# A change to a kernel

A Trainium2 kernel in raw Bass. Each change is traced through the code before it is run; then its result is given, and at the end why.

## The inputs

From the reference program:

~~~python
D_MODEL = 1024
BATCH = 1
SEQ = 1024
DEPTH = 2
DEC_BATCH = 8
DEC_SEQ = 4
PAST_LEN = 4096
PAGE_SIZE = 128
N_A_LAYERS = DEPTH // 2
N_B_LAYERS = DEPTH - N_A_LAYERS
MLSTM_HEADS = 8
MLSTM_DV = D_MODEL // MLSTM_HEADS
MLSTM_DQK = MLSTM_DV // 2
MLSTM_CHUNK = 64
MLSTM_IN = 2 * MLSTM_HEADS * MLSTM_DQK + 2 * MLSTM_HEADS * MLSTM_DV + 2 * MLSTM_HEADS
ATTN_HEAD_DIM = 64
ATTN_Q_HEADS = D_MODEL // ATTN_HEAD_DIM
ATTN_KV_HEADS = 4
ATTN_GROUP = ATTN_Q_HEADS // ATTN_KV_HEADS
WINDOW = 128
N_BUCKETS = 32
MAX_EXACT = N_BUCKETS // 2
MAX_DISTANCE = 128
D_FF = 4 * D_MODEL
EPS = 1e-6
kernel_name = "yoco_mlstm_swa_sink_hybrid_step"
F32 = jnp.float32
_drawn_inputs = setup_inputs
def setup_inputs(seed: int = 0) -> dict:
    key = jax.random.key(seed)
    ks = jax.random.split(key, 24)
    nrm = jax.random.normal
    H, DK, DV = MLSTM_HEADS, MLSTM_DQK, MLSTM_DV
    HQD = ATTN_Q_HEADS * ATTN_HEAD_DIM
    return {
        "x_prompt": nrm(ks[0], (BATCH, SEQ, D_MODEL), F32),
        "x_sample": nrm(ks[1], (DEC_BATCH, DEC_SEQ, D_MODEL), F32),
        "state_C": 0.3 * nrm(ks[2], (N_A_LAYERS, DEC_BATCH, H, DK, DV), F32),
        "state_n": 0.3 * nrm(ks[3], (N_A_LAYERS, DEC_BATCH, H, DK), F32),
        "state_m": 0.5 * nrm(ks[4], (N_A_LAYERS, DEC_BATCH, H), F32),
        "cache_k": nrm(ks[5], (DEC_BATCH, WINDOW, ATTN_KV_HEADS, ATTN_HEAD_DIM), F32),
        "cache_v": nrm(ks[6], (DEC_BATCH, WINDOW, ATTN_KV_HEADS, ATTN_HEAD_DIM), F32),
        "norm_mix": 1.0 + 0.02 * nrm(ks[7], (DEPTH, D_MODEL), F32),
        "norm_ffn": 1.0 + 0.02 * nrm(ks[8], (DEPTH, D_MODEL), F32),
        "w_mlstm_in": nrm(ks[9], (N_A_LAYERS, D_MODEL, MLSTM_IN), F32) * D_MODEL ** -0.5,
        "b_igate": 0.1 * nrm(ks[10], (N_A_LAYERS, H), F32),
        "b_fgate": jnp.linspace(3.0, 6.0, H, dtype=F32)[None, :] + 0.1 * nrm(ks[11], (N_A_LAYERS, H), F32),
        "mlstm_norm": 1.0 + 0.02 * nrm(ks[12], (N_A_LAYERS, H * DV), F32),
        "w_mlstm_out": nrm(ks[13], (N_A_LAYERS, H * DV, D_MODEL), F32) * (H * DV) ** -0.5,
        "kv_norm": 1.0 + 0.02 * nrm(ks[14], (D_MODEL,), F32),
        "w_kv": nrm(ks[15], (D_MODEL, 2 * ATTN_KV_HEADS * ATTN_HEAD_DIM), F32) * D_MODEL ** -0.5,
        "w_q": nrm(ks[16], (N_B_LAYERS, D_MODEL, HQD), F32) * D_MODEL ** -0.5,
        "attn_sinks": 0.5 * nrm(ks[17], (N_B_LAYERS, ATTN_Q_HEADS), F32),
        "w_attn_out": nrm(ks[18], (N_B_LAYERS, HQD, D_MODEL), F32) * HQD ** -0.5,
        "rel_bias": 0.5 * nrm(ks[19], (N_BUCKETS, ATTN_Q_HEADS), F32),
        "w_up": nrm(ks[20], (DEPTH, D_MODEL, D_FF), F32) * D_MODEL ** -0.5,
        "w_down": nrm(ks[21], (DEPTH, D_FF, D_MODEL), F32) * D_FF ** -0.5,
        "final_norm": 1.0 + 0.02 * nrm(ks[22], (D_MODEL,), F32),
    }
def setup_inputs(seed=0):
    import zlib
    import numpy as np
    out = dict(_drawn_inputs(seed))
    spreads = {}
    factors = {'mlstm_norm': 5.324,
     'kv_norm': 22.695,
     'attn_sinks': 35.569,
     'final_norm': 22.609,
     'norm_ffn': 4.111}
    for name, (base, spread) in spreads.items():
        noise = np.random.default_rng([zlib.crc32(name.encode()), seed]).standard_normal(out[name].shape)
        drawn = base * np.exp(spread * noise) if base else spread * noise
        out[name] = __import__('jax').numpy.asarray(drawn.astype(out[name].dtype))
    for name, factor in factors.items():
        out[name] = (out[name] * factor).astype(out[name].dtype)
    return out
~~~

## The kernel

This version passes the check below. Parts that the changes do not touch are left out, as marked.

~~~python
from contextlib import ExitStack
import concourse.bass as bass
from concourse import mybir
F32 = mybir.dt.float32
F32R = mybir.dt.float32r
ALU = mybir.AluOpType
ACT = mybir.ActivationFunctionType
AX_X = mybir.AxisListType.X
P = 128
D = 1024
SEQ = 1024
DEC_B, DEC_S = 8, 4
SAMP = DEC_B * DEC_S
TOK = SEQ + SAMP
KD = D // P
TB = 3
TN = TOK // TB
HEADS, DK, DV = 8, 64, 128
NPAIR = HEADS // 2
LC = 128
NCH = SEQ // LC
NT = NCH + 1
NEND = NCH + DEC_B
QH, KVH, HD = 16, 4, 64
WIN = 128
FF = 4096
EPS = 1e-6
NEG = -1e30
BAND = 3 * WIN
SKEY = WIN + SAMP
S_PAIR = 1
NF = FF // (2 * P)
S_MLP0 = S_PAIR + 8 * NPAIR
S_KV = S_MLP0 + 4 * NF
S_MLP1 = S_KV + 20
MIX0, FFN0, KV, MIX1, FFN1, FINAL, HEAD = range(7)
IN_ORDER = (2, 3, 1, 0)
def slab_order():
    order = [("in", 0, c) for c in IN_ORDER]
    for pr in range(NPAIR):
        order += [("in", pr, 4), ("in", pr, 5)]
        if pr > 0:
            order += [("out", pr - 1, 0), ("out", pr - 1, 1)]
        if pr + 1 < NPAIR:
            order += [("in", pr + 1, c) for c in IN_ORDER]
    return order + [("out", NPAIR - 1, 0), ("out", NPAIR - 1, 1)]
SLABS = slab_order()
FIRST = [sum(1 if kind == "in" else 4 for kind, _, _ in SLABS[:p]) for p in range(len(SLABS) + 1)]
PLACE = {slab: p for p, slab in enumerate(SLABS)}
STEPS = 30
PERIOD = [8 * PLACE["in", pr, 4] for pr in range(NPAIR)] + [8 * PLACE["out", NPAIR - 1, 0]]
def evacuated(slab):
    return TB * FIRST[PLACE[slab] + 1]
HELD = 6
PIECES = [slice(0, 3 * LC), slice(3 * LC, 6 * LC), slice(6 * LC, SEQ), slice(SEQ, TOK)]
def window(pr, step):
    lo, n = PERIOD[pr], PERIOD[pr + 1] - PERIOD[pr] - (HELD if pr == NPAIR - 1 else 0)
    return range(lo + n * step // STEPS, lo + n * (step + 1) // STEPS)
ATT = ([("kv", c) for c in (2, 3, 0, 1)] + [("q", n) for n in range(6)] + [("out", c) for c in range(4)] +
       [("q", 6), ("q", 7)] + [("out", 4 + c) for c in range(4)])
AFIRST = [sum(2 if kind == "out" else 1 for kind, _ in ATT[:p]) for p in range(len(ATT) + 1)]
APLACE = {slab: p for p, slab in enumerate(ATT)}
BLK0 = TB * FIRST[len(SLABS)]
UNITS = (QH // 2) * NCH
SAMPLE_AT = (23, 55)
def att_window(u):
    def place(u):
        if u < 30:
            return 43 + u
        if u < 32:
            return 72
        if u < 37:
            return min(80, 72 + 2 * (u - 31))
        if u < 43:
            return min(112, 80 + (16 * (u - 36) + 2) // 3)
        if u < 47:
            return 112 + 2 * (u - 42)
        if u < 54:
            return 120 + (8 * (u - 46)) // 7
        return 128 + max(0, u - 63)
    return range(place(u - 1), place(u))
LAST = [slice(0, 3 * P), slice(3 * P, 6 * P), slice(6 * P, TOK)]
PASSES = [(LAST[0], (0,)), (LAST[0], (1,)), (LAST[1], (0, 1)), (LAST[2], (0, 1))]
def q_place(n):
    return APLACE["q", n]
class At:
    def __init__(self, const, index=None, per=0):
        self.const, self.index, self.per = const, index, per
    def __add__(self, n):
        return At(self.const + n, self.index, self.per)
    def half(self):
        return At(self.const // 2, self.index, self.per // 2)
    def times(self, n):
        return At(self.const * n, self.index, self.per * n)
    @property
    def value(self):
        assert self.const > 0
        return self.place
    @property
    def place(self):
        return self.const if self.index is None else self.index * self.per + self.const
    @property
    def parity(self):
        return self.const % 2
class Links:
    def __init__(self):
        self.n, self.index, self.per = 0, None, 0
    @property
    def next(self):
        self.n += 1
        return self.n if self.index is None else self.index * self.per + self.n
    def enter(self, index, per):
        self.index, self.per, self.start = index, per, self.n
    def leave(self, trips):
        assert self.n - self.start == self.per, (self.n - self.start, self.per)
        self.n, self.index = self.start + self.per * trips, None
HN = TOK // 2
QN = HN // 2
FIRST_H, SECOND_H = slice(0, HN), slice(HN, TOK)
EVEN, ODD = slice(0, KD, 2), slice(1, KD, 2)
PLAIN = 2
FILLS = (0, 1, 3, 2, 4, 5, 6)
POS = {j: i + 1 for i, j in enumerate(FILLS)}
UP_SLOT = (2, 3, 0, 1, 2, 3, 0)
LAYER_FILLS, LAYER_ROWS, LAYER_UPS = 11 * NF - 10, 8 * NF, NF - PLAIN
GROUP = {0: 0, 4: 0, 1: 4, 2: 2, 5: 2, 3: 6, 6: 6}
STEPS_OF = {"U2": 1, "U3": 2, "C11": 3, "U4": 4, "C22": 5, "C21": 6, "C12": 7}
T_AT = {(name, j): 4 * i + j + 1 for i, name in enumerate(("T1", "T3", "T2", "T4")) for j in range(4)}
def plain(s):
    return s if s < S_KV else s - 4 * NF
def static(f, n):
    return f.index is None and f.const == n
def is_plain(f):
# ... lines 134 to 160 left out
def build(nc, io):
    with ExitStack() as ctx:
# ... lines 163 to 265 left out
                return t_ops[name]
            rows, v = {"B11": (EVEN, FIRST_H), "B21": (ODD, FIRST_H), "B22": (ODD, SECOND_H), "T4": (EVEN, SECOND_H)}[name]
            return x_hi[:, rows, v], x_lo[:, rows, v]
        phase = ExitStack()
        o_hi = sb("o_hi", [P, 4, TOK], F32R, where=phase)
        o_lo = sb("o_lo", [P, 4, TOK], F32R, where=phase)
        k_t = sb("k_t", [P, 2, TOK], where=phase)
        v_tok = sb("v_tok", [P, NT, KVH * HD], where=phase)
        bias = sb("bias", [P, 8, 2 * WIN], where=phase)
        q_t = sb("q_t", [P, 2, TOK], where=phase)
        q_m = sb("q_m", [P, DEC_B, SAMP], where=phase)
        kp_t = sb("kp_t", [P, DEC_B, P], where=phase)
        k_new = kp_t[:, 0:4].rearrange("p b n -> p (b n)").rearrange("p (i n) -> p i n", i=2)
        k_past, v_past = (x[:, 0:DEC_B * P].rearrange("p (b n) -> p b n", b=DEC_B) for x in (act_a, act_b))
        sp_t = act_a[:, 0:2 * P].rearrange("p (a n) -> p a n", a=2)
        sp_new = act_a[0:SAMP, 2 * P:4 * P].rearrange("p (a n) -> p a n", a=2)
        prob = sb("prob", [P, 3, 2, 2 * WIN + 2], where=phase)
        prob_t = sb("prob_t", [P, 2, 4, P], where=phase)
        stat = sb("stat", [P, 3, 6], where=phase)
        s_stat = sb("s_stat", [P, 6], where=phase)
        sinks = sb("sinks", [P, QH], where=phase)
        sink_rows = sb("sink_rows", [P, 1], where=phase)
        s_bias = sb("s_bias", [P, 2, SKEY], where=phase)
        s_prob = sb("s_prob", [P, 2, SKEY + 1], where=phase)
        phase.close()
        phase = ExitStack()
        y_out = sb("y_out", [P, 4, D], where=phase)
        sb("above_y_out", [P, 2 * 4 * HN - 4 * D], where=phase)
        wl_hi = sb("wl_hi", [P, 4, 1024], F32R, where=phase)
        wl_lo = sb("wl_lo", [P, 4, 1024], F32R, where=phase)
        phase.close()
        acc = ctx.enter_context(nc.psum_tensor("acc", [P, 8, 512], F32))
        band_d = io["band"]
        band_copies = nc.dram_tensor("band_copies", (QH, P, BAND), F32, kind="Internal").ap()
        def gate_group():
            return acc[:, 0:TB, 0:TN]
        def sum_banks(no):
            return (6, 7) if no in (0, 2) else (3, 7)
        def halves(layer, j):
            g = (GROUP[j] + 4 * layer) % 8
            return acc[:, g:g + 2, 0:QN]
        def row_banks(layer, k):
            g = (4 * (k % 2) + 4 * layer) % 8
            return acc[:, g:g + TB, 0:TN]
        def blocks(ap, t=TB):
            return ap.rearrange("p (t n) -> p t n", t=t)
        z_of = (act_a[:], act_b[:])
        def w_slot(w, q, k):
            return w[:, q // 2, 512 * (q % 2):512 * (q % 2) + 512].rearrange("p (k m) -> p k m", k=k)
        def raw(s, k):
            return w_raw[:, s.parity].rearrange("p (k m) -> p k m", k=k)
        def up_source(s, j):
            if j in (1, 2, 6):
                return s_tmp[:]
            return raw(s if j in (3, 5) else s + 1, 8)[:, ODD if j in (4, 5) else EVEN]
        def down_source(s, c):
            return raw(s + c // 2, 2)[:, :, 256 * (c % 2):256 * (c % 2) + 256]
        def cols(t):
            return slice(t * P, t * P + (P if t < NCH else SAMP))
        def size(t):
            return P if t < NCH else SAMP
        def block_of(g):
            return acc[:, 4 + g % 4, 0:TN]
        def att_block(g):
            bank = g % 4 if g >= BLK0 + 4 * TB else (g - BLK0) % 6
            return acc[:, bank, 0:TN]
        def sample_bank(gp):
            g = BLK0 + TB * AFIRST[q_place(4 if gp == 0 else 7)] + TB
            return g % 4, g - TB
        def span(b):
            return slice(TN * b, TN * b + TN)
        ident_in = sem("ident_in")
        const_in = sem("const_in")
        x_loaded = [sem(f"x_loaded{i}") for i in range(2)]
        w_loaded = [sem(f"w_loaded{i}") for i in range(2)]
        gate_in = sem("gate_in")
        hi_split = sem("hi_split")
        lo_split = sem("lo_split")
        gate_ready = sem("gate_ready")
        gate_taken = sem("gate_taken")
        x_final = sem("x_final")
        xh_ready = sem("xh_ready")
        xl_ready = sem("xl_ready")
        tile_squared = sem("tile_squared")
        tile_summed = sem("tile_summed")
        chunk_squared = sem("chunk_squared")
        chunk_summed = sem("chunk_summed")
        ssq_ready = sem("ssq_ready")
        ssum_ready = sem("ssum_ready")
        ssum_taken = sem("ssum_taken")
        ms_ready = sem("ms_ready")
        rstd_ready = sem("rstd_ready")
        xt_ready = sem("xt_ready")
        xt_taken = sem("xt_taken")
        small_ready = sem("small_ready")
        small_taken = sem("small_taken")
        band_out = sem("band_out")
        dve_done = sem("dve_done")
        act_done = sem("act_done")
        pool_done = sem("pool_done")
        gate_arg = sem("gate_arg")
        gate_fun = sem("gate_fun")
        quads_ready = sem("quads_ready")
        tok_ready = sem("tok_ready")
        tok_taken = sem("tok_taken")
        m_out = sem("m_out")
        sig_done = sem("sig_done")
        blk_ready = sem("blk_ready")
        blk_taken = sem("blk_taken")
        pair_go = sem("pair_go")
        dec_arg = sem("dec_arg")
        dec_ready = sem("dec_ready")
        c_loaded = sem("c_loaded")
        p1_ready = sem("p1_ready")
        sc_ready = sem("sc_ready")
        v_ready = sem("v_ready")
        d_ready = sem("d_ready")
        e_ready = sem("e_ready")
        a_ready = sem("a_ready")
        p2_ready = sem("p2_ready")
        i_ready = sem("i_ready")
        p3_ready = sem("p3_ready")
        c_ready = sem("c_ready")
        nd_ready = sem("nd_ready")
        sq_ready = sem("sq_ready")
        rs_ready = sem("rs_ready")
        hn_ready = sem("hn_ready")
        p4_ready = sem("p4_ready")
        ht_taken = sem("ht_taken")
# ... lines 395 to 440 left out
        o_taken = sem("o_taken")
# ... lines 442 to 462 left out
        def _(sp):
            def load_slab(s, srcs):
# ... lines 465 to 467 left out
                elif s.const > 1:
# ... lines 469 to 538 left out
            def mlp_loads(layer):
# ... lines 540 to 544 left out
                def up(f, s):
                    for i in range(2):
# ... lines 547 to 549 left out
                        elif static(f, 1):
# ... lines 551 to 553 left out
                def down(f, s):
                    src = down_w[bass.ds(f.times(2 * P).place, 2 * P), :].rearrange("(k p) m -> p k m", p=P)
                    for i in range(2):
                        if static(f, 0):
                            used = up_fills(layer, At(1)) + (1 + i)
                        elif not static(f, NF - 1):
# ... lines 560 to 614 left out
            for p, (kind, n) in enumerate(ATT):
# ... lines 616 to 618 left out
                elif kind == "q":
# ... lines 620 to 655 left out
        def _(act):
# ... lines 657 to 664 left out
            def square(norm, k):
# ... lines 666 to 669 left out
                elif m + k > 0:
                    act.wait_ge(chunk_summed, (KD - 1) * m + max(k - 1, 0))
                nc.scalar.activation((act_a, act_b)[k % 2][:], x_res[:, k], ACT.Square).then_inc(chunk_squared, 1)
            def prepare(no, norm, k):
# ... lines 674 to 676 left out
                elif norm == MIX1:
                    act.wait_ge(blk_ready, BLK0 + TB * 4)
# ... lines 679 to 692 left out
            def plain_high(layer, f, s, i):
                if static(f, 0):
                    act.wait_ge(blk_ready, (TB * FIRST[len(SLABS) - 1 + i], BLK0 + TB * AFIRST[len(ATT) - 1 + i])[layer])
# ... lines 696 to 700 left out
            def up_high(layer, f, s, j):
# ... lines 702 to 704 left out
                elif static(f, 2):
# ... lines 706 to 713 left out
            def down_high(layer, f, s, c):
                if static(f, 0):
                    act.wait_ge(tile_done, 4 * layer + 3 + c // 2)
                elif static(f, NF - 1):
# ... lines 718 to 812 left out
            def dense(chunks):
                for i in chunks:
# ... lines 815 to 822 left out
                    if k == 1 and p > 0 and SLABS[p - 1][0] == "in" and SLABS[p - 1][2] >= 4:
                        _, pr, c = SLABS[p - 1]
                        act.wait_ge(blk_taken, TB * FIRST[p])
# ... lines 826 to 902 left out
            def mlp(layer):
# ... lines 904 to 937 left out
                def down(f, s):
# ... lines 939 to 946 left out
                    elif static(f, NF - 1):
# ... lines 948 to 961 left out
            def att_dense(chunks):
                for i in chunks:
                    p, k = divmod(i, 8)
                    if k == 0:
                        if p > 0:
                            act.wait_ge(blk_ready, BLK0 + TB * AFIRST[p])
                        if p + 1 < len(ATT):
                            split(At(S_KV + p + 1))
                        else:
                            plain_high(1, At(0), At(S_MLP1), 0)
# ... lines 972 to 985 left out
            def o_high(n, v, done):
                if n == 4:
                    act.wait_ge(blk_ready, BLK0 + TB * AFIRST[APLACE["out", 3] + 1])
                act.wait_ge(o_taken, done)
# ... lines 990 to 1004 left out
            att_dense(range(1))
            root(2)
            att_dense(range(1, 32))
            for k in range(KD):
                prepare(3, MIX1, k)
            att_dense(range(32, 42))
            for u in range(UNITS + 3):
                if u < UNITS:
                    exps(u)
                att_dense(att_window(u))
                if 1 <= u <= UNITS:
                    copy_t(u - 1)
                if u >= 10 and u % 8 == 2 and u < UNITS + 2:
                    n = (u - 10) // 8
                    o_high(n, slice(0, SEQ), 8 * n + 8)
                if u == UNITS:
                    o_high(7, slice(0, 6 * P), UNITS - 2)
                if u == UNITS + 2:
                    o_high(7, slice(6 * P, SEQ), UNITS)
                for gp in range(2):
                    sample(gp, u - SAMPLE_AT[gp])
            for c in range(4):
                att_dense(range(8 * APLACE["out", 4 + c] + (3 if c == 0 else 0), 8 * APLACE["out", 4 + c] + 8))
# ... lines 1028 to 1031 left out
        def _(pool):
# ... lines 1033 to 1102 left out
            for u in range(UNITS):
# ... lines 1104 to 1124 left out
        def _(dve):
# ... lines 1126 to 1351 left out
            def dense(chunks):
                for i in chunks:
# ... lines 1354 to 1357 left out
                    elif k == 3:
                        plain_low(0, At(0), At(S_MLP0), 0)
                    if kind == "in" and k == 7:
                        dst = pair[pr % 2][:, c]
                        for b in range(TB):
# ... lines 1363 to 1370 left out
                            x.then_inc(blk_taken, 1)
                    if kind == "out" and k % 2 == 1:
                        row, out = 4 * c + k // 2, FIRST[p] + k // 2
                        for b in range(TB):
                            g = TB * out + b
                            dve.wait_ge(blk_ready, g + 1)
                            V.tensor_tensor(x_res[:, row, span(b)], x_res[:, row, span(b)], block_of(g), ALU.add
                                            ).then_inc(blk_taken, 1)
                        if pr == NPAIR - 1:
                            dve.wait_ge(blk_taken, TB * (out + 1))
# ... lines 1381 to 1407 left out
            def units(pr):
# ... lines 1409 to 1502 left out
                for c in range(NT):
# ... lines 1504 to 1523 left out
                    elif c + 2 == NT:
                        sample_inputs()
                    elif pr + 1 < NPAIR:
# ... lines 1527 to 1548 left out
            def mlp(layer):
# ... lines 1550 to 1596 left out
                def down(f, s):
                    for k in range(KD):
# ... lines 1599 to 1605 left out
                        elif not static(f, NF - 1):
# ... lines 1607 to 1617 left out
                        elif static(f, NF - 2):
# ... lines 1619 to 1630 left out
            def att_dense(chunks):
                for i in chunks:
                    p, k = divmod(i, 8)
                    kind, n = ATT[p]
                    if k == 3 and p + 1 < len(ATT):
                        split(At(S_KV + p + 1))
                    elif k == 3:
                        plain_low(1, At(0), At(S_MLP1), 0)
                    if kind != "out" and k == 7:
                        g0 = BLK0 + TB * AFIRST[p]
                        if kind == "kv":
                            dst = (k_t[:, 0], k_t[:, 1], act_a[:], act_b[:])[n]
                        else:
                            dst = q_t[:, n % 2]
                            if n >= 2:
                                dve.wait_ge(ol_ready, n)
                        for b in range(TB):
                            dve.wait_ge(blk_ready, g0 + b + 1)
                            if kind == "kv":
                                x = V.tensor_tensor(dst[:, span(b)], att_block(g0 + b), rstd[:, span(b)], ALU.mult)
                            else:
                                x = V.scalar_tensor_tensor(dst[:, span(b)], att_block(g0 + b), HD ** -0.5, rstd[:, span(b)],
                                                           ALU.mult, ALU.mult)
                            x.then_inc(blk_taken, 1)
                        if kind == "q":
                            dve.wait_ge(blk_taken, g0 + TB)
                            if n == 4:
                                dve.wait_ge(sk_ready, 4)
                            for e in range(2):
                                h, c = slice(HD * e, HD * e + HD), 16 * e + 4 * (n % 4)
                                x = V.tensor_copy(q_m[h, :, c:c + 4], dst[h, SEQ:].rearrange("p (b q) -> p b q", b=DEC_B))
                            x.then_inc(q_ready, 1)
                    if kind == "out" and k % 4 == 3:
                        gp, c = divmod(n, 4)
                        row, out = 2 * c + k // 4, AFIRST[p] + k // 4
                        for b in range(TB):
                            g = BLK0 + TB * out + b
                            dve.wait_ge(blk_ready, g + 1)
                            V.tensor_tensor(x_res[:, row, span(b)], x_res[:, row, span(b)], att_block(g), ALU.add
                                            ).then_inc(blk_taken, 1)
                        if gp == 1:
                            dve.wait_ge(blk_taken, BLK0 + TB * (out + 1))
                            mark(x_final)
                            prepare(4, FFN1, row)
# ... lines 1675 to 1694 left out
            def outputs(u):
                n, b = divmod(u, NCH)
                dve.wait_ge(o_ready, u + 1)
                V.tensor_copy(q_t[:, n % 2, cols(b)], acc[:, 7, 0:P]).then_inc(o_taken, 1)
            def sample(gp, step):
                bank = acc[:, sample_bank(gp)[0]]
# ... lines 1701 to 1706 left out
                if step in (1, 2):
                    dve.wait_ge(sk_ready, 7 * gp + step)
                    V.tensor_copy(kp_t[:, 4 * step - 4:4 * step], bank.rearrange("p (b s) -> p b s", s=WIN)).then_inc(sk_taken, 1)
                if step in (3, 4):
                    half = step - 3
                    dve.wait_ge(sk_ready, 7 * gp + step)
                    V.tensor_tensor_reduce(s_prob[:, half, 0:SKEY], bank[:, 0:SKEY], s_bias[:, half], -1.0,
# ... lines 1714 to 1723 left out
                if step == 6:
                    dve.wait_ge(sk_ready, 7 * gp + 5)
                    V.tensor_copy(sp_t, bank[:, 0:256].rearrange("p (a n) -> p a n", a=2))
                    V.tensor_copy(sp_new, bank[0:SAMP, 256:512].rearrange("p (a n) -> p a n", a=2)).then_inc(sk_taken, 1)
                if step == 7:
                    dve.wait_ge(sk_ready, 7 * gp + 6)
                    V.tensor_copy(o_s, bank[:, 0:256].rearrange("p (a n) -> p a n", a=2)).then_inc(sk_taken, 1)
                if step == 8:
                    dve.wait_ge(sh_ready, gp + 1)
                    for e in range(2):
                        h = slice(HD * e, HD * e + HD)
                        ov = bank[h, 0:2 * P].rearrange("p (b e h q) -> p e h b q", b=DEC_B, e=2, h=4)
# ... lines 1736 to 1740 left out
            att_dense(range(4))
            mean_square(2)
            dve.wait_ge(rstd_ready, 2)
            att_dense(range(4, 20))
            for i in range(2):
# ... lines 1746 to 1749 left out
                att_dense(range(20 + i, 21 + i))
            dve.wait_ge(bias_in, 16)
            V.tensor_scalar(sinks[:], sinks[:], -1.0, None, ALU.mult).then_inc(sinks_set, 1)
            att_dense(range(22, 28))
            for k in range(6):
                prepare(3, MIX1, k)
            att_dense(range(28, 32))
            for k in range(6, KD):
                prepare(3, MIX1, k)
            att_dense(range(32, 36))
# ... lines 1760 to 1763 left out
            att_dense(range(36, 42))
            dve.wait_ge(sinks_set, 1)
            maxima(0)
            for u in range(UNITS + 3):
                if 1 <= u <= UNITS:
# ... lines 1769 to 1771 left out
                if u + 1 < UNITS:
                    maxima(u + 1)
                att_dense(att_window(u))
                for gp in range(2):
                    sample(gp, u - SAMPLE_AT[gp])
            att_dense(range(8 * APLACE["out", 4] + 3, 8 * len(ATT)))
            mlp(1)
        @block.tensor
        def _(pe):
# ... lines 1781 to 1794 left out
            def sum_squares(no):
                def between(k):
                    b0, b1 = sum_banks(no)
                    if k == 4:
                        if no == 1:
                            pe.wait_ge(blk_taken, BLK0)
                        if no == 2:
                            pe.wait_ge(row_taken, LAYER_ROWS)
                        if no == 3:
                            pe.wait_ge(blk_taken, BLK0 + TB * AFIRST[len(ATT)])
# ... lines 1805 to 1829 left out
            def dense(chunks):
                for i in chunks:
# ... lines 1832 to 1834 left out
                    n, kk = divmod(k, n_k)
# ... lines 1836 to 1839 left out
                    hi, lo = (w[:, s % 2].rearrange("p (k m) -> p k m", k=n_k)[:, kk, P * n:P * n + P] for w in (w_hi, w_lo))
                    mh, ml = (x_hi[:, kk], x_lo[:, kk]) if kind == "in" else (y_hi[pr % 2][:, kk], y_lo[pr % 2][:, kk])
                    for b in range(TB):
                        g = TB * (FIRST[p] + n) + b
                        if kk == 0 and g == 2:
# ... lines 1845 to 1847 left out
                        if kk == 0 and g >= 4:
                            pe.wait_ge(blk_taken, g - 3)
                        T.matmul(block_of(g), hi, mh[:, span(b)], start=(kk == 0), stop=False)
                        T.matmul(block_of(g), hi, ml[:, span(b)], start=False, stop=False)
                        x = T.matmul(block_of(g), lo, mh[:, span(b)], start=False, stop=(kk == n_k - 1))
                        if kk == n_k - 1:
                            x.then_inc(blk_ready, 1)
            def units(pr):
# ... lines 1856 to 1937 left out
                pe.wait_ge(blk_taken, evacuated(("in", pr, 1)))
                part1(0)
                dense(window(pr, 0))
                pe.wait_ge(blk_taken, evacuated(("in", pr, 0)))
# ... lines 1942 to 1998 left out
            def last_down(s):
                splits = down_fills(1, At(NF - 2)).const
                for n, (v, fs) in enumerate(PASSES):
                    b = n - 1
                    for row in range(KD):
# ... lines 2004 to 2010 left out
                        elif i > 2:
# ... lines 2012 to 2031 left out
            def mlp(layer):
# ... lines 2033 to 2066 left out
                            T.matmul(out[:, q], hi[:, k], ml[:, k, v], start=False, stop=False)
                            x = T.matmul(out[:, q], lo[:, k], mh[:, k, v], start=False, stop=(k == 3))
                    x.then_inc(up_done, 1)
                def up(f, s):
                    if is_plain(f):
                        tile(f, s, 0)
                        tile(f, s, 1)
                        return
                    b = f + (LAYER_UPS * layer - PLAIN)
                    rows = f.times(8) + (LAYER_ROWS * layer - 8)
                    product(f, 0, [(row_taken, rows + -1)])
                    product(f, 1, [(row_taken, rows)])
                    product(f, 2, [])
                    product(f, 3, [])
                    product(f, 4, [(z_act, b + 1)])
                    product(f, 5, [(z_dve, b.times(7) + STEPS_OF["U2"])])
                    product(f, 6, [(z_dve, b.times(7) + STEPS_OF["U3"])])
                def down(f, s):
                    rows = f.times(8) + LAYER_ROWS * layer
                    done = (f + (LAYER_UPS * layer - PLAIN + 2)).times(7)
                    for k in range(KD):
                        if k == 0:
                            pe.wait_ge(hl_ready, (f + (NF * layer + 1)).times(2).value)
                        if k % 2 == 0:
                            pe.wait_ge(op_lo, (down_fills(layer, f) + (k // 2 + 1)).value)
                        if k >= 2 or static(f, NF - 1):
                            pe.wait_ge(row_taken, (rows + (k - 1)).value)
                        elif static(f, 0):
                            pe.wait_ge(tile_taken, 4 * layer + 3 + k)
                        else:
                            pe.wait_ge(z_dve, (done + (k - 1)).value)
                        q = down_slot(f, k // 2)
                        hi, lo = (w_slot(w, q, 2)[:, :, P * (k % 2):P * (k % 2) + P] for w in (w_hi, w_lo))
                        out = row_banks(layer, k)
                        for c in range(2):
                            mh, ml = h_hi[:, f.parity, c], h_lo[:, f.parity, c]
                            for b in range(TB):
                                T.matmul(out[:, b], hi[:, c], mh[:, span(b)], start=(c == 0), stop=False)
                                T.matmul(out[:, b], hi[:, c], ml[:, span(b)], start=False, stop=False)
                                x = T.matmul(out[:, b], lo[:, c], mh[:, span(b)], start=False, stop=(c == 1))
                        x.then_inc(row_done, 1)
                walk_mlp(pe, layer, up, down, (None, last_down)[layer])
            mlp(0)
            def att_dense(chunks):
                for i in chunks:
                    p, k = divmod(i, 8)
                    kind, j = ATT[p]
                    s, n_k = S_KV + p, 4 if kind == "out" else 8
                    n, kk = divmod(k, n_k)
                    if k == 0:
                        pe.wait_ge(lo_split, plain(s) + 1)
                        if kind == "out" and j % 4 == 0:
                            pe.wait_ge(ol_ready, 5 if j == 0 else 8)
                            pe.wait_ge(sl_ready, 1 + j // 4)
                    if p == 0:
                        pe.wait_ge(xl_ready, KD * 2 + k + 1)
                    if p == 4:
                        pe.wait_ge(xl_ready, KD * 3 + k + 1)
                    if (kind, j, k) == ("out", 4, 3):
                        pe.wait_ge(ol_ready, 10)
                    hi, lo = (w[:, s % 2].rearrange("p (k m) -> p k m", k=n_k)[:, kk, P * n:P * n + P] for w in (w_hi, w_lo))
                    mh, ml = (o_hi[:, kk], o_lo[:, kk]) if kind == "out" else (x_hi[:, kk], x_lo[:, kk])
                    for b in range(TB):
                        g = BLK0 + TB * (AFIRST[p] + n) + b
                        if kk == 0 and g >= BLK0 + 5 * TB:
                            pe.wait_ge(blk_taken, g - 3)
                        elif kk == 0 and g >= BLK0 + 2 * TB:
                            pe.wait_ge(blk_taken, g - 5)
                        elif kk == 0:
                            pe.wait_ge(row_taken, LAYER_ROWS - (1 if g < BLK0 + TB else 0))
                        if (kind, j, k, b) == ("q", 5, 0, 0):
                            pe.wait_ge(sl_ready, 1)
                        T.matmul(att_block(g), hi, mh[:, span(b)], start=(kk == 0), stop=False)
                        T.matmul(att_block(g), hi, ml[:, span(b)], start=False, stop=False)
                        x = T.matmul(att_block(g), lo, mh[:, span(b)], start=False, stop=(kk == n_k - 1))
                        if kk == n_k - 1:
                            x.then_inc(blk_ready, 1)
                    if p == 3 and k < KD - 1:
                        x.then_inc(x_free, 1)
                    if p == 0:
                        sum_squares(2)(k)
            def scores(u):
                n, b = divmod(u, NCH)
                gp, lo = n // 4, WIN if b == 0 else 0
                if b == 0:
                    pe.wait_ge(q_ready, n + 1)
                if u > 0:
                    pe.wait_ge(mx_ready, u)
                for e in range(2):
                    h = slice(HD * e, HD * e + HD)
                    x = T.matmul(acc[:, 4 + e, lo:256], q_t[h, n % 2, cols(b)],
                                 k_t[h, gp, P * b - P + lo:P * b + P], start=True, stop=True)
                x.then_inc(s_ready, 1)
            def transposes(u):
                r = u % 3
                pe.wait_ge(pr_ready, u + 1)
                pe.wait_ge(*((kvt_taken, 3) if u == 0 else (tc_ready, u)))
                for e in range(2):
                    for k in range(1 if u % NCH == 0 else 0, 2):
                        at = P * (2 * e + k)
                        x = T.transpose(acc[:, 6, at:at + P], prob[:, r, e, P * k:P * k + P], ident[:])
                x.then_inc(t_ready, 1)
            def values(u):
                n, b = divmod(u, NCH)
                r, k0 = u % 2, 1 if b == 0 else 0
                pe.wait_ge(tc_ready, u + 1)
                if u >= 1:
                    pe.wait_ge(o_taken, u)
                for e in range(2):
                    g = HD * (2 * (n // 4) + e)
                    for k in range(k0, 2):
                        x = T.matmul(acc[HD * e:HD * e + HD, 7, 0:P], v_tok[:, b - 1 + k, g:g + HD],
                                     prob_t[:, r, 2 * e + k], start=(k == k0), stop=(k == 1))
                x.then_inc(o_ready, 1)
            def sample(gp, step):
                at, before = sample_bank(gp)
                bank = acc[:, at]
                if step in (0, 1):
                    if step == 0:
                        pe.wait_ge(samp_in, 16 * 22 * (gp + 1))
                        pe.wait_ge(blk_taken, before)
                    else:
                        pe.wait_ge(sk_taken, 6 * gp + 1)
                    for b in range(4):
                        x = T.transpose(bank[:, P * b:P * b + P], k_past[:, 4 * step + b], ident[:])
                    x.then_inc(sk_ready, 1)
                if step in (2, 3):
                    half = step - 2
                    pe.wait_ge(q_ready, 4 * gp + 4)
                    pe.wait_ge(sk_taken, 6 * gp + step)
                    for b in range(4):
                        rows = slice(SAMP * b, SAMP * b + SAMP)
                        T.matmul(bank[rows, 0:WIN], q_m[:, 4 * half + b], kp_t[:, 4 * half + b], start=True, stop=True)
                    for b in range(4):
                        rows = slice(SAMP * b, SAMP * b + SAMP)
                        x = T.matmul(bank[rows, WIN:SKEY], q_m[:, 4 * half + b], k_t[:, gp, SEQ:], start=True, stop=True)
                    x.then_inc(sk_ready, 1)
                if step == 5:
                    pe.wait_ge(sn_ready, gp + 1)
                    for half in range(2):
                        T.transpose(bank[:, P * half:P * half + P], s_prob[:, half, 0:WIN], ident[:])
                        x = T.transpose(bank[0:SAMP, 256 + P * half:256 + P * half + P], s_prob[:, half, WIN:SKEY], ident[:])
                    x.then_inc(sk_ready, 1)
                if step == 6:
                    pe.wait_ge(sk_taken, 6 * gp + 5)
                    for half in range(2):
                        for b in range(4):
                            rows = slice(SAMP * b, SAMP * b + SAMP)
                            T.matmul(bank[rows, P * half:P * half + P], sp_t[:, half, rows], v_past[:, 4 * half + b],
                                     start=True, stop=False)
                        for b in range(4):
                            rows = slice(SAMP * b, SAMP * b + SAMP)
                            out = bank[rows, P * half:P * half + P]
                            x = T.matmul(out, sp_new[:, half, rows], v_tok[0:SAMP, NCH, P * gp:P * gp + P], start=False, stop=True)
                    x.then_inc(sk_ready, 1)
                if step == 7:
                    pe.wait_ge(sk_taken, 6 * gp + 6)
                    for half in range(2):
                        x = T.transpose(bank[:, P * half:P * half + P], s_prob[:, half, 0:P], ident[:])
                    x.then_inc(sk_ready, 1)
            att_dense(range(19))
            pe.wait_ge(blk_taken, BLK0 + 2 * TB)
            pe.wait_ge(ssum_taken, 6)
            for i in range(2):
                if i == 1:
                    pe.wait_ge(kvt_taken, 1)
                for t in range(4 * i, 4 * i + 4):
                    for g, v in enumerate((act_a, act_b)):
                        at = 256 * (t % 2) + P * g
                        x = T.transpose(acc[:, 6 + t % 4 // 2, at:at + P], v[:, cols(t)], ident[:])
                x.then_inc(kvt_ready, 1)
                att_dense(range(19 + 2 * i, 21 + 2 * i))
            att_dense(range(23, 35))
            pe.wait_ge(blk_taken, BLK0 + 4 * TB)
            pe.wait_ge(kvt_taken, 2)
            for g, v in enumerate((act_a, act_b)):
                T.transpose(acc[0:SAMP, 6, P * g:P * g + P], v[:, cols(NCH)], ident[:])
            for i, t in enumerate((NCH - 1, NCH)):
                n = size(t)
                for g in range(2):
                    at = 256 * i + P * g
                    x = T.transpose(acc[0:n, 7, at:at + P], k_t[:, g, cols(t)], ident[:])
            x.then_inc(kvt_ready, 1)
            att_dense(range(35, 42))
            scores(0)
            for u in range(UNITS + 3):
                if u + 1 < UNITS:
                    scores(u + 1)
                att_dense(att_window(u))
                if 1 <= u <= UNITS:
                    transposes(u - 1)
                if 2 <= u <= UNITS + 1:
                    values(u - 2)
                for gp in range(2):
                    sample(gp, u - SAMPLE_AT[gp])
            att_dense(range(8 * APLACE["out", 4] + 3, 8 * len(ATT)))
            pe.wait_ge(o_taken, UNITS)
            mlp(1)
_INS = ["x_prompt", "x_sample", "state_C", "state_n", "state_m", "cache_k", "cache_v", "norm_mix", "norm_ffn",
        "w_mlstm_in", "b_igate", "b_fgate", "mlstm_norm", "w_mlstm_out", "kv_norm", "w_kv", "w_q", "attn_sinks",
        "w_attn_out", "rel_bias", "w_up", "w_down", "final_norm"]
_OUTS = [("y_prompt", (1, SEQ, D)), ("y_sample", (DEC_B, DEC_S, D)),
         ("C_prompt", (1, 1, HEADS, DK, DV)), ("n_prompt", (1, 1, HEADS, DK)), ("m_prompt", (1, 1, HEADS)),
         ("k_prompt", (1, WIN, KVH, HD)), ("v_prompt", (1, WIN, KVH, HD)),
         ("C_sample", (1, DEC_B, HEADS, DK, DV)), ("n_sample", (1, DEC_B, HEADS, DK)), ("m_sample", (1, DEC_B, HEADS)),
         ("k_sample", (DEC_B, WIN, KVH, HD)), ("v_sample", (DEC_B, WIN, KVH, HD))]
def _shape_constants():
    import math
    import numpy as np
    f = np.float32
    t = np.arange(P)
    s = np.arange(SAMP)
    same = s[:, None] // DEC_S == s[None, :] // DEC_S
    start = np.zeros(TOK, bool)
    start[0:SEQ:LC] = True
    start[SEQ::DEC_S] = True
    dist = 2 * WIN - 1 - np.arange(BAND)
    valid = (dist >= 0) & (dist < WIN)
    near = np.maximum(dist, 1).astype(f)
    large = 16 + (np.log(near / f(16)) / f(math.log(128 / 16)) * f(16)).astype(np.int32)
    bucket = np.where(dist < 16, np.maximum(dist, 0), np.minimum(large, 31))
    one_hot = np.zeros((33, BAND), f)
    one_hot[np.where(valid, bucket, 32), np.arange(BAND)] = 1
    return {
        "ident": np.eye(P, dtype=f),
        "flip": np.eye(P, dtype=f)[::-1],
        "causal": np.where(t[:, None] <= t[None, :], f(0), f(NEG)).astype(f),
        "s_causal": np.where(same & (s[:, None] <= s[None, :]), f(0), f(NEG)).astype(f),
        "s_batch": np.broadcast_to(s[None, None, :] // DEC_S == np.arange(DEC_B)[None, :, None],
                                   (P, DEC_B, SAMP)).astype(f),
        "s_rows": (s[:, None] // DEC_S == np.arange(DEC_B)[None, :]).astype(f),
        "reset_mul": np.broadcast_to(np.where(start, f(0), f(1)), (HEADS, TOK)).astype(f),
        "reset_add": np.broadcast_to(np.where(start, f(NEG), f(0)), (HEADS, TOK)).astype(f),
        "one_hot": one_hot,
    }
def kernel(**inputs):
    import concourse.bacc as _bacc
    import numpy as _np
    from concourse.bass_utils import run_bass_kernel_spmd as _run
    nc = _bacc.Bacc("TRN2", target_bir_lowering=False, num_devices=1, dynamic_dma_scratch_size=1024)
    arrays, io = {}, {}
    for name, a in [(n, inputs[n]) for n in _INS] + list(_shape_constants().items()):
        arrays[f"in_{name}"] = _np.ascontiguousarray(a)
        io[name] = nc.dram_tensor(f"in_{name}", a.shape, F32, kind="ExternalInput").ap()
    for name, shape in _OUTS:
        io[name] = nc.dram_tensor(f"out_{name}", shape, F32, kind="ExternalOutput").ap()
    io["band"] = nc.dram_tensor("band_scratch", (QH, BAND), F32, kind="Internal").ap()
    io["band4"] = nc.dram_tensor("band4_scratch", (QH, DEC_S, BAND), F32, kind="Internal").ap()
    build(nc, io)
    r = _run(nc, [arrays], core_ids=[0])
    return tuple(r.results[0][f"out_{name}"] for name, _ in _OUTS)
~~~

## The check

Each version is built for the chip and then run in the instruction-level simulator with its race detector on. The run must end, and the outputs must be finite and agree with the reference within bounds. A version can fail by a data race, a semaphore race, a deadlock, NaN or inf, wrong values, a read of memory that it has not written, or a refusal by the build. The simulator fills memory that was never written with NaN and refuses most reads of bytes that still belong to an earlier tile.

## Change 1, to the kernel above

~~~diff
--- before.py
+++ after.py
@@ -66,7 +66,7 @@
 def att_window(u):
     def place(u):
         if u < 30:
-            return 43 + u
+            return 43 + 2 * ((u + 1) // 2)
         if u < 32:
             return 72
         if u < 37:
~~~

### Trace

1. The diff has one hunk. In `place(u)` for u < 30, the value changes from 43+u to `43 + 2 * ((u + 1) // 2)`. `att_window` feeds `att_dense` on the scalar, vector and tensor queues alike. Chunk i maps to slab p = i//8, k = i%8, so it sets when `att_block` banks are written and when `blk_ready`, `blk_taken`, `lo_split` and `sl_ready` are waited on.

2. Values by hand. Old: place(-1)=42, place(0)=43, place(1)=44. New: place(-1)=43+2·0=43, place(0)=43, place(1)=45, place(2)=45, place(3)=47, place(28)=71, place(29)=43+30=73. Then place(30)=place(31)=72 and place(32)=74 as before.
 - u=0: range(43,43) is empty; it was chunk 42.
 - u=1: 43, 44. u=2: none. u=3: 45, 46. u=5: 47, 48.
 - u=13: 55, 56. u=23: 65, 66.
 - u=29: range(71,73) is 71, 72. u=30: range(73,72) is empty. u=31: range(72,72) is empty. u=32: range(72,74) is 72, 73.

3. Is chunk 42 issued elsewhere? The tensor queue's preamble ends with `att_dense(range(35, 42))`, the others with `range(36, 42)` or `range(32, 42)`. All stop at 41, so 42 is lost. It is p=5, k=2: `("q", 1)` with kk=2. Blocks g = 168+15..17 (BLK0 = 3·56 = 168) lack one of eight contraction chunks. kk=7 still closes the group and increments `blk_ready`, so counts hold, while q head pair 1 gets finite wrong values. This matters only if the run ends.

4. Do the other moved chunks starve anyone early? Slab ends 47, 55, 63 and 71 fall at u=5, 13, 21 and 29, the same u as before. For n=1, `scores(8)` is issued at u=7 and needs `q_ready` 2, given at chunk 47 in u=5. Sample step 0 at u=23 waits `blk_taken` for `before`: g = 168+24+3 = 195, so before = 192, meaning q3's blocks, evacuated at chunk 63 in u=21. That closes. Chunk 71 on the vector queue waits `sk_ready` 4 for n=4; tensor step 3 gives it at u=26. That closes as well.

5. Chunk 72 at u=29 is p=9, `("q", 5)`, k=0. The tensor code says `if (kind, j, k, b) == ("q", 5, 0, 0): pe.wait_ge(sl_ready, 1)`. Its first block is g=168+27=195, bank 195%4=3, and `sample_bank(0)` is also 195%4=3. Thus the wait guards the bank that sample group 0 is still using. Where does the sample stand? With SAMPLE_AT[0]=23, u=29 is step 6, u=30 is step 7 and u=31 is step 8.

6. Order inside tensor iteration u=29: `scores(30)`, `att_dense(att_window(29))`, `transposes(28)`, `values(27)`, `sample(0, 6)`. The `sl_ready` wait therefore stands before `sample(0, 6)` in the same queue, and before `sample(0, 7)` too. Previously chunk 72 came at u=32, after all of them.

7. Can `sl_ready` reach 1 without them? The vector queue's step 7 waits `sk_ready, 7 * gp + 6` and reads `o_s` from the bank; the sixth increment is the tensor's step 6, since steps 0,1,2,3,5 give only five. The queue's step 8 waits `sh_ready` and reads the step-7 transposes through `ov`. The exact `sl_ready` increment is left out of the printed lines. Its users show its meaning: the out projection waits `sl_ready, 1 + j // 4` before reading `o_lo`, whose sample columns come from the transposed bank of step 7. The same count releases the bank for q5, so it must follow the last reader of that bank.
 The vector queue itself cannot pass step 7 at u=30 either, as `sk_ready` stays at 5. The cycle is: tensor waits `sl_ready`; that needs sample output; that needs tensor steps 6 and 7, queued behind the wait.

8. Does another wait hold before this? At chunk 72, `lo_split` for slab p=9 is made by the vector queue at k=3 of p=8, chunk 67 (u=25). `blk_taken` g-3 = 192 is already met. The tensor queue reaches the `sl_ready` wait and stops.

9. Duplicate of chunk 72 at u=32: on the tensor queue it restarts with `start=(kk == 0)`. On the scalar queue k=0 would call `split(At(S_KV + p + 1))` twice and could upset split counts. Both lie beyond the stall.

10. Is a race possible before the stall? The scalar queue's early chunk 72 waits `blk_ready` 168+3·9 = 195, met by chunk 71. The tensor write to bank 3 is held by the wait, so it never collides with the sample. No unordered access appears in the printed lines up to u=29.

11. Weighing: the stall at u=29 holds on every schedule and comes before any output comparison. The missing chunk 42 would give wrong values only in a run that ends. The forecast is a deadlock, with the unprinted `sl_ready` increment as the sole reservation.

Verdict before the run: it deadlocks (chance of passing: 1 in 100).

### Result

The version deadlocked.

~~~text
DeadlockException: Deadlock detected!
simulate(): machine quiescent with 37 timeline(s) still parked — deadlock:
  core 0 I-14503: parked on SemWait { wait: SyncWait { sync_type: semaphore, id: 210, ant_name: Some("sl_ready"), wait_mode: sem_ge_imm, wait_value: Some(1), wait_reg: None }, receive_overhead_ns: 29 }
  core 0 I-2018: parked on SemWait { wait: SyncWait { sync_type: semaphore, id: 203, ant_name: Some("t_ready"), wait_mode: sem_ge_imm, wait_value: Some(29), wait_reg: None }, receive_overhead_ns: 8 }
  core 0 I-3232: parked on SemWait { wait: SyncWait { sync_type: semaphore, id: 203, ant_name: Some("t_ready"), wait_mode: sem_ge_imm, wait_value: Some(29), wait_reg: None }, receive_overhead_ns: 35 }
[cut]
~~~

## Trying a fix

Steps 5 to 7 found it: the parked `sl_ready` wait for 1 is chunk 72's, pulled to u=29; `t_ready` 29 is `transposes(28)`, queued behind it. The message is cut. The repair must cap `place(29)` at 72 and, by step 3, restore `place(-1)` to 42.

~~~diff
--- before.py
+++ after.py
@@ -67,5 +67,5 @@
     def place(u):
         if u < 30:
-            return 43 + 2 * ((u + 1) // 2)
+            return 42 if u < 0 else min(72, 43 + 2 * ((u + 1) // 2))
         if u < 32:
             return 72
~~~

Unit 0 gets chunk 42, odd units 1 to 27 keep their pairs, unit 29 gets 71 alone, and 72 returns to unit 32, so every chunk is issued once in order. Slab ends keep their units. Chunks 48, 56 and 64 now wait for `blk_taken` from the same unit, as chunk 84 already does at u=37; the failed run passed those pairs. A race among left-out lines is the remaining risk, and a small one. Chance of passing: 93 in 100.

The patched version passed the check.

By the code, chunk 42 is issued again and chunk 72 is back at u=32, and the run passed, so the patch cures both faults without adding a wait. It gives up the last pair, since u=29 holds chunk 71 alone; the pairs at odd units 1 to 27 stay. Cap and restored seam passed together, and neither was tested alone. The patched version was not run on a chip. No other printed line needs the same mend.

## Why change 1 failed

The deciding rule comes from the code: a wait must not stand before work of its own queue that its increment needs. Before the change, `return 43 + u` made `place(29)` 72, and the branch `if u < 32:` gave 72 for `place(30)` and `place(31)` too. Chunk 72 thus came at u=32, behind the sample steps. A chip would hang too: each engine has one instruction stream, and the Trainium skill's hang debugging page lists unsatisfiable semaphore waits as a cause.

The trace in hindsight. The forecast of a deadlock was right, and steps 5 to 7 decided it. The recount agrees: BLK0=168, g=195, `before`=192, and five `sk_ready` increments before step 6.

Step 7 rested on the left-out `sl_ready` increment. The parked wait bears out that no count came before the tensor queue's sample steps 6 and 7, though the line itself stays unseen.

Step 3's second fault is real by the code, as `place(-1)` is 43. The patched version has neither this nor step 9's duplicate chunk 72. No run shows what either would do to the values, since the failing run stopped before any comparison.

To carry over. When a schedule function that several queues share is changed, compute its windows at the seams with the fixed ranges for lost or repeated chunks. For each chunk that moves earlier, check that its waits do not depend on work issued later on the same queue.
